# A change to a kernel

A Trainium2 kernel in Tile. Each change is traced through the code before it is run; then its result is given, and at the end why.

## The inputs

From the reference program:

~~~python
D_MODEL = 2048
BATCH = 1
SEQ = 256
DEPTH = 1
D_RNN = 2048
N_RNN_BLOCKS = 8
RNN_BLOCK = D_RNN // N_RNN_BLOCKS
CONV_WIDTH = 4
LRU_C = 8.0
N_Q_HEADS = 32
N_KV_HEADS = 4
HEAD_DIM = 64
Q_GROUP = N_Q_HEADS // N_KV_HEADS
WINDOW = 128
ATTN_BLOCK = 128
ROPE_THETA = 10000.0
D_FF = 4 * D_MODEL
RMS_EPS = 1e-6
NEG_INF = -1e30
IN_SPLITS = (D_RNN, D_RNN, N_Q_HEADS * HEAD_DIM, N_KV_HEADS * HEAD_DIM, N_KV_HEADS * HEAD_DIM, D_MODEL, D_MODEL)
IN_OFFSETS = tuple(int(o) for o in np.cumsum(IN_SPLITS)[:-1])
D_IN = int(sum(IN_SPLITS))
kernel_name = "hybrid_rglru_swa_sink_gated_block"
_drawn_inputs = setup_inputs
def setup_inputs(seed: int = 0) -> dict:
    key = jax.random.key(seed)
    ks = jax.random.split(key, 20)
    f32 = jnp.float32
    L = DEPTH
    def nrm(k, shape, scale):
        return jax.random.normal(k, shape, f32) * scale
    def gain(k):
        return 1.0 + 0.05 * jax.random.normal(k, (L, D_MODEL), f32)
    x = jax.random.normal(ks[0], (BATCH, SEQ, D_MODEL), f32)
    positions = jnp.broadcast_to(jnp.arange(SEQ, dtype=jnp.int32)[None, :], (BATCH, SEQ))
    u = jax.random.uniform(ks[9], (L, D_RNN), f32, 0.9, 0.999)
    a0 = u ** (1.0 / LRU_C)
    lru_lambda = jnp.log(a0) - jnp.log1p(-a0)
    return {
        "x": x,
        "positions": positions,
        "norm_mix_pre": gain(ks[1]),
        "w_in": nrm(ks[2], (L, D_MODEL, D_IN), D_MODEL ** -0.5),
        "conv_w": nrm(ks[3], (L, CONV_WIDTH, D_RNN), CONV_WIDTH ** -0.5),
        "conv_b": nrm(ks[4], (L, D_RNN), 0.01),
        "w_rg_a": nrm(ks[5], (L, N_RNN_BLOCKS, RNN_BLOCK, RNN_BLOCK), RNN_BLOCK ** -0.5),
        "b_rg_a": nrm(ks[6], (L, D_RNN), 0.01),
        "w_rg_x": nrm(ks[7], (L, N_RNN_BLOCKS, RNN_BLOCK, RNN_BLOCK), RNN_BLOCK ** -0.5),
        "b_rg_x": nrm(ks[8], (L, D_RNN), 0.01),
        "lru_lambda": lru_lambda,
        "attn_sinks": nrm(ks[10], (L, N_Q_HEADS), 0.5),
        "w_rnn_proj": nrm(ks[11], (L, D_RNN, D_MODEL), D_RNN ** -0.5),
        "w_attn_proj": nrm(ks[12], (L, N_Q_HEADS * HEAD_DIM, D_MODEL), (N_Q_HEADS * HEAD_DIM) ** -0.5),
        "w_out": nrm(ks[13], (L, D_MODEL, D_MODEL), D_MODEL ** -0.5),
        "norm_mix_post": gain(ks[14]),
        "norm_mlp_pre": gain(ks[15]),
        "w_mlp_up": nrm(ks[16], (L, D_MODEL, D_FF), D_MODEL ** -0.5),
        "w_mlp_down": nrm(ks[17], (L, D_FF, D_MODEL), D_FF ** -0.5),
        "norm_mlp_post": gain(ks[18]),
    }
def setup_inputs(seed=0):
    import zlib
    import numpy as np
    out = dict(_drawn_inputs(seed))
    spreads = {}
    factors = {'b_rg_a': 40.888, 'b_rg_x': 23.429, 'attn_sinks': 3.938}
    for name, (base, spread) in spreads.items():
        noise = np.random.default_rng([zlib.crc32(name.encode()), seed]).standard_normal(out[name].shape)
        drawn = base * np.exp(spread * noise) if base else spread * noise
        out[name] = __import__('jax').numpy.asarray(drawn.astype(out[name].dtype))
    for name, factor in factors.items():
        out[name] = (out[name] * factor).astype(out[name].dtype)
    return out
~~~

## The kernel

This version passes the check below. Parts that the changes do not touch are left out, as marked.

~~~python
from contextlib import ExitStack
import numpy as np
import concourse.bass as bass
import concourse.tile as tile
from concourse import mybir
from concourse.masks import make_identity
F32 = mybir.dt.float32
F32R = mybir.dt.float32r
I32 = mybir.dt.int32
AF = mybir.ActivationFunctionType
ALU = mybir.AluOpType
AX = mybir.AxisListType
P = 128
D = 2048
S = 256
TB = 2
KT = 16
NH, NKV, HD = 32, 4, 64
DFF = 8192
EPS = 1e-6
# ... lines 21 to 27 stand in the diff
    for _ in range(7):
        c = float(np.floor(rest / lsb) * lsb)
        parts.append(c)
# ... lines 31 to 36 stand in the diff
        self.raw, self.parts = {}, {}
# ... lines 38 to 49 stand in the diff
        while self.split < min(n, 2 * len(self.chunks)):
            j = self.split
            if j // 2 in self.sums:
                self.split_sums(j)
                self.split += 2
                continue
            self.load_to(j + 1)
            self.parts[j] = self.two_parts(self.raw.pop(j), j)
            self.split += 1
    def two_parts(self, src, j):
        hi = self.pool.tile([P, 1024], F32R, tag="whi", bufs=WHALF, name=f"whi{j}")
        lo = self.pool.tile([P, 1024], F32R, tag="wlo", bufs=WHALF, name=f"wlo{j}")
        self.pin(self.nc.scalar.copy(hi, src))
        self.pin(self.nc.vector.tensor_tensor(lo, src, hi.bitcast(F32), ALU.subtract))
        return hi, lo
    def split_high(self):
        j = self.split
        self.load_to(j + 1)
        hi = self.pool.tile([P, 1024], F32R, tag="whi", bufs=WHALF, name=f"whi{j}")
        self.pin(self.nc.scalar.copy(hi, self.raw[j]))
        self.split += 1
        self.high.append((j, hi))
        return hi
    def split_low(self):
        j, hi = self.high.pop(0)
        lo = self.pool.tile([P, 1024], F32R, tag="wlo", bufs=WHALF, name=f"wlo{j}")
        self.pin(self.nc.vector.tensor_tensor(lo, self.raw.pop(j), hi.bitcast(F32), ALU.subtract))
        self.parts[j] = hi, lo
    def split_sums(self, j):
# ... lines 79 to 105 stand in the diff
            self.ahead(j)
        else:
# ... lines 108 to 113 stand in the diff
        return self.parts.pop(j)
PRIO = 300
WARM = 10
AHEAD = 6
HELD_LAST = 5
R2_AT = 2
FIRST = 8
def layer(tc, x, few, kx_first, kx_rest, pos_row, gains, w_q, w_xy, w_rg, w_g, w_rp, w_ap, w_out,
          w_up, w_dn, out):
    nc = tc.nc
    ctx = ExitStack()
    enter = ctx.enter_context
    const = enter(tc.tile_pool(name="const", bufs=1))
    big = enter(tc.tile_pool(name="big", bufs=12))
    wpool = enter(tc.tile_pool(name="w", bufs=2))
    psa = enter(tc.tile_pool(name="psa", bufs=2, space=bass.MemoryType.PSUM))
    pairs = [psa, psa]
    mm = nc.tensor.matmul
    chunks = [None] * (FIRST // 2)
    for g in range(NKV):
        chunks += [w_g[16 + 4 * g + i] for i in range(4)]
        chunks += [w_q[4 * g + i] for i in range(4)]
    def xy_chunks(m):
        return [w_xy[4 * m + i] for i in range(4)] + [w_xy[16 + 4 * m + i] for i in range(4)]
    for m in range(4):
        chunks += xy_chunks(m)
        if m < 2:
            chunks += [w_ap[8 * m + i] for i in range(8)]
        if m < 3:
            chunks += [w_rg[m]]
    def four(w, n):
        return [w[4 * n + i] for i in range(4)]
    chunks += four(w_g, 0) + [w_rg[3]] + four(w_g, 1)
    for n in range(4):
        chunks += four(w_rp, n)
# ... lines 149 to 159 stand in the diff
    def flat(t):
        return t.rearrange("p a b c -> p (a b c)")
    ws = Stream(nc, wpool, chunks, lambda name: flat(unit(name, F32)), sums)
    def units(name):
        return [unit(f"{name}{i}") for i in range(4)]
    def bank(pool, name):
        return pool.tile([P, 512], F32, tag=pool.name, name=name)
    waiting = []
    def pump(n=1):
        for _ in range(n):
            while waiting:
                try:
                    next(waiting[0])
                    break
                except StopIteration:
                    waiting.pop(0)
    def pair(name):
        pool = pairs[0]
        pairs.append(pairs.pop(0))
        return pool.tile([P, 2, 2, S], F32, tag="pair" + pool.name, name=name)
    def a_pair(acts, out, prio=0):
        ps = pair("ps")
        def run(j, part, ks=range(8)):
            f, half = j // 2, j % 2
            for k in ks:
                kt = half * 8 + k
                a, w = acts[kt // 4][:, kt % 4], parts[j][part][:, k * P : k * P + P]
                if part:
# ... lines 188 to 191 left out
        at = ws.at
        parts = [ws.half()]
        run(0, 0)
        parts.append(ws.half(False))
        run(1, 0)
        pump()
        parts.append(ws.half(False))
        run(2, 0, (0,))
        run(0, 1)
        ws.ahead(at + 1)
        pump()
        run(1, 1)
        ws.ahead(at + 2)
        run(2, 1)
        parts.append(ws.half(False))
# ... lines 207 to 209 left out
        ws.ahead(at + 3)
        run(3, 0)
        pump()
        with tc.high_priority(prio) if prio else ExitStack():
            nc.scalar.copy(out, ps[:, :, 1, :])
            nc.vector.tensor_tensor(out, ps[:, :, 0, :], out, ALU.add)
    def b_step(banks, acts, kt, hi, lo, last, tbs=(0, 1)):
        a = acts[kt // 4][:, kt % 4]
        first = kt == 0
        nb = len(banks[tbs[0]])
        for tb in tbs:
            t = slice(tb * P, tb * P + P)
            for n in range(nb):
                mm(banks[tb][n], a[:, 0, t], hi[:, n * 512 : n * 512 + 512], start=first, stop=False)
            for n in range(nb):
                mm(banks[tb][n], a[:, 0, t], lo[:, n * 512 : n * 512 + 512], start=False, stop=False)
            for n in range(nb):
                mm(banks[tb][n], a[:, 1, t], hi[:, n * 512 : n * 512 + 512], start=False, stop=last)
    def b_pass512(acts, banks, every=2):
        for j in range(8):
            hi, lo = ws.half()
            for i in range(2):
                c = slice(i * 512, i * 512 + 512)
                b_step([[b] for b in banks], acts, 2 * j + i, hi[:, c], lo[:, c], 2 * j + i == KT - 1)
            if (j + 1) % every == 0:
                pump()
        return banks
    def two_banks(name):
# ... lines 238 to 243 stand in the diff
    psb = ctx_ps.enter_context(tc.tile_pool(name="psb", bufs=2, space=bass.MemoryType.PSUM))
    psm = ctx_ps.enter_context(tc.tile_pool(name="psm", bufs=2, space=bass.MemoryType.PSUM))
    def t2(name, dt=F32):
        return pa.tile([P, 512], dt, tag="t2", bufs=T2, name=name)
    x_v = x.rearrange("(t p) d -> t p d", p=P)
    def quarter(q):
        return slice(q * 512, q * 512 + 512)
    tiny = const.tile([P, 194], F32, name="tiny")
    ifr, sink = [tiny[:, a : a + 32] for a in (0, 32)]
    vec = tiny[:, 64:192].rearrange("p (a b) -> p a b", a=8)
    pos_i = tiny[:, 192:194].bitcast(I32)
    kx, at = [], 0
    for k in range(KT):
        if k % 2 == 0:
            place, at = flat(unit(f"kx{k}", F32)), 0
        n = 512 + S + (KT if k == 0 else 0)
        kx.append(place[:, at : at + n])
        at += n
        (nc.scalar if k in (1, 3) else nc.sync).dma_start(kx[k], kx_rest[k - 1] if k else kx_first)
        if k == 5:
            nc.sync.dma_start(tiny, few)
    gcol = kx[0][:, 512 + S :]
    ws.load_to(FIRST + WRAW)
    x_nat = [[t2("xq") for q in range(4)] for tb in range(TB)]
    for tb in range(TB):
# ... lines 269 to 276 left out
    sq3 = const.tile([P, TB, 5], F32, name="sq3")
# ... lines 278 to 290 left out
    hT = units("hT")
    pin = ws.pin = tc.keep_in_program_order
    def part(k):
        q, i, g, src = k // 4, k % 4, gcol[:, k : k + 1], kx[k][:, 512 : 512 + S]
        pin(nc.scalar.activation(hT[q][:, i, 0, :], src, AF.Copy, scale=g))
        pin(nc.vector.scalar_tensor_tensor(hT[q][:, i, 1, :], src, g, hT[q][:, i, 0, :].bitcast(F32), ALU.mult,
                                           ALU.subtract))
    kv = [bank(psb, f"kv{tb}") for tb in range(TB)]
    def kv_step(kt, hi, lo):
        c, src = quarter(kt % 2), kx[kt][:, 0:512]
        if kt:
            pin(nc.scalar.copy(hi[:, c], src))
        else:
            pin(nc.vector.tensor_copy(hi[:, c], src))
        part(kt)
        pin(nc.vector.tensor_tensor(lo[:, c], src, hi[:, c].bitcast(F32), ALU.subtract))
        for x, w in ((0, hi), (1, hi), (0, lo)):
            for tb in range(TB):
                pin(mm(kv[tb], hT[kt // 4][:, kt % 4, x, tb * P : tb * P + P], w[:, c],
                       start=kt == 0 and w is hi and x == 0, stop=kt == KT - 1 and w is lo))
    def squares(tb):
        for q in range(4):
            x, into = x_nat[tb][q], sq[:, 0, tb, q : q + 1]
            nc.scalar.activation(x, x, AF.Square, accum_out=into)
# ... lines 315 to 323 left out
    def angles():
        pin(nc.vector.tensor_copy(posf, pos_i))
        for tb in range(TB):
            pin(nc.vector.tensor_scalar(ang[:, tb, :], ifr, posf[:, tb : tb + 1], None, ALU.mult))
        pin(nc.vector.tensor_scalar(turns, ang, 1.0 / TWO_PI, None, ALU.mult))
        yield
        pin(nc.vector.tensor_scalar(turns, turns, 12582912.0, 12582912.0, ALU.add, ALU.subtract))
        for i, part in enumerate(two_pi_parts()):
            if i % 3 == 2:
                yield
            pin(nc.vector.scalar_tensor_tensor(ang, turns, -part, ang, ALU.mult, ALU.add))
# ... lines 335 to 343 left out
    for kt in range(KT):
        if kt % 2 == 0:
            halves = [wpool.tile([P, 1024], F32R, tag=tag, bufs=WHALF, name=f"{tag}{kt // 2}") for tag in ("whi", "wlo")]
        kv_step(kt, *halves)
        if kt > 8 and kt % 2:
            next(angle, None)
    sines()
    ws.pin = lambda i: i
    ws.ahead(ws.at - 1)
    r0, r0h = [], []
    rT = pa.tile([P, S], F32, name="rT")
    def first_norm():
        spread = t2("spread")
        for tb in range(TB):
# ... lines 358 to 360 left out
            r0.append(r)
            r0h.append(half)
# ... lines 363 to 366 left out
    def spread_r0(spread):
        pr = bank(psm, "pr")
        for tb in range(TB):
            t = slice(tb * P, tb * P + P)
            mm(pr[:, t], ones, spread[:, t], start=True, stop=True)
        nc.scalar.copy(rT, pr[:, 0:S])
    mask1 = pa.tile([P, S], F32, name="mask1")
    nc.gpsimd.memset(mask1, 0.0)
    nc.gpsimd.affine_select(out=mask1, in_=mask1, compare_op=ALU.is_gt, fill=NEG, base=0, pattern=[[1, S]],
                            channel_multiplier=-1)
    nc.gpsimd.affine_select(out=mask1, in_=mask1, compare_op=ALU.is_ge, fill=NEG, base=P, pattern=[[-1, S]],
                            channel_multiplier=1)
    mask0 = mask1[:, P:S]
    def rope(ps, tb, heads, dsts):
# ... lines 381 to 385 left out
        c3 = cc[:, tb].rearrange("p a b -> p (a b)").unsqueeze(1).to_broadcast([P, heads, HD])
        s3 = ss[:, tb].rearrange("p a b -> p (a b)").unsqueeze(1).to_broadcast([P, heads, HD])
# ... lines 388 to 393 left out
    kT = pa.tile([P, NKV, S], F32, name="kT")
    def keys_values(banks):
        yield
        squares(0)
        yield
        squares(1)
        yield
        spread = first_norm()
        turned = []
        for tb in range(TB):
# ... lines 404 to 407 left out
            turned.append(k2)
            yield
        yield
        for tb, k2 in enumerate(turned):
# ... lines 412 to 414 left out
            nc.scalar.copy(kT[:, :, tb * P : tb * P + P], ps.rearrange("p (g t) -> p g t", g=NKV))
            yield
        spread_r0(spread)
    yatt = []
    def attention(g, banks):
        qT = pa.tile([P, 4, S], F32, tag="qT", bufs=2, name=f"qT{g}")
        for tb in range(TB):
            qr = t2("qr")
            rope(banks[tb], tb, 8, [qr.rearrange("p (h d) -> p h d", h=8)])
            yield
# ... lines 425 to 427 left out
            nc.scalar.copy(qT[:, :, tb * P : tb * P + P], ps.rearrange("p (g t) -> p g t", g=4))
        yatt.append(unit(f"yatt{g}"))
        yield
        sk = sink[:, 8 * g : 8 * g + 8]
        rooms, stats, tiles = {}, {}, {}
        def scores(tb, j, both):
            w = P * (1 + tb)
            per = 512 // w
            if j == 0:
                rooms[tb] = flat(unit("s", F32)).rearrange("p (n c) -> p n c", c=512)
                stats[tb] = pa.tile([P, 4, 8], F32, tag="stat", bufs=3, name="stat")
# ... lines 439 to 446 left out
        def masked(tb, j, both):
            w = P * (1 + tb)
            per = 512 // w
            for par in range(2):
                at = par * 4 + j * per
                s3 = rooms[tb][:, at // per, :].rearrange("p (h k) -> p h k", h=per)
                mk = (mask1 if tb else mask0).unsqueeze(1).to_broadcast([P, per, w])
                nc.vector.scalar_tensor_tensor(s3, both[par].rearrange("p (h k) -> p h k", h=per), HD ** -0.5, mk,
                                               ALU.mult, ALU.add)
                nc.vector.tensor_reduce(stats[tb][:, 0, at : at + per], s3, AX.X, ALU.max)
                tiles[tb].append((s3, at))
# ... lines 458 to 463 left out
        def exponents(tb, which):
            stat = stats[tb]
            per = 512 // (P * (1 + tb))
            for k in which:
                s3, at = tiles[tb][k]
                for i in range(per):
                    c = slice(at + i, at + i + 1)
                    nc.scalar.activation(s3[:, i, :], s3[:, i, :], AF.Exp, bias=stat[:, 1, c],
                                         accum_out=stat[:, 3, c])
        def shares(tb):
# ... lines 474 to 478 left out
            for s3, at in tiles[tb]:
                nc.vector.tensor_tensor(s3, s3, stat[:, 2, at : at + per].unsqueeze(2).to_broadcast([P, per, w]),
                                        ALU.mult)
        pT = {}
        def turn_probs(tb, pars=(0, 1)):
            nk = 1 + tb
            per = 4 // nk
            if tb and 0 in pars:
                rooms["pT"] = flat(unit("pT", F32)).rearrange("p (n c) -> p n c", c=512)
            room_p = rooms["pT"] if tb else rooms[tb][:, 2:4, :]
            for par in pars:
                for kb in range(nk):
                    ps = bank(psb if last_group and tb and par else psm, "pt")
                    for h in range(4):
                        s3, at = tiles[tb][h // per * 2 + par]
                        nc.tensor.transpose(ps[:, h * P : h * P + P], s3[:, h % per, kb * P : kb * P + P], ident)
                    t = room_p[:, par * nk + kb, :]
                    nc.scalar.copy(t, ps)
                    pT[tb, par, kb] = t
        last_group = g == NKV - 1
        one = scores(0, 0, [bank(psm, "sc") for par in range(2)])
        two = scores(1, 0, [bank(psb, "sc") for par in range(2)])
        if not last_group:
            three = scores(1, 1, two_banks("sc"))
        masked(*one)
        maxima(0)
        exponents(0, (0, 1))
        yield
        masked(*two)
        yield
        if last_group:
            yield
# ... lines 511 to 514 left out
        yield
        shares(0)
        exponents(1, (1,))
        yield
        exponents(1, (2, 3))
        yield
        turn_probs(0)
        shares(1)
        yield
        yield
        turn_probs(1, (0,))
        if not last_group:
            yield
        turn_probs(1, (1,))
        yield
        if last_group:
            yield
        for tb in range(TB):
# ... lines 533 to 539 left out
            nc.scalar.copy(hi, p3)
            nc.vector.tensor_tensor(yatt[g][:, :, 1, tb * P : tb * P + P], p3, hi.bitcast(F32), ALU.subtract)
    waiting.append(keys_values(kv))
# ... lines 543 to 545 left out
    for g in range(NKV):
        m1.append(pa.tile([P, TB, 512], F32, tag="m1", bufs=4, name=f"m1{g}"))
        for tb, b in enumerate(b_pass512(hT, two_banks("g"), 1)):
            nc.scalar.activation(m1[g][:, tb], b, AF.Tanh, scale=r0h[tb])
        waiting.append(attention(g, b_pass512(hT, [bank(psb, f"q{tb}") for tb in range(TB)], 1)))
# ... lines 551 to 573 left out
    rst_i = t2("rst_i", I32)[:, 0:S]
    nc.sync.dma_start(rst_i, pos_row.partition_broadcast(P))
    rst = small("rst", [P, S])
    keep = small("keep", [P, S])
# ... lines 578 to 584 left out
    def conv(n, xc):
        p3 = wide(t2("px"))
        a_pair(hT, p3)
        nc.vector.tensor_tensor(p3, p3, rT.unsqueeze(1).to_broadcast([P, 2, S]), ALU.mult)
        x3 = wide(xc)
        for f in range(2):
# ... lines 591 to 593 left out
            for back in (1, 2, 3):
                nc.vector.scalar_tensor_tensor(x3[:, f, back:], p3[:, f, : S - back],
                                               vec[:, 3 - back, c : c + 1], x3[:, f, back:], ALU.mult, ALU.add)
        xs = pa.tile([P, 2, 2, S], F32R, tag="xs", bufs=2, name="xs")
        nc.scalar.copy(xs[:, :, 0, :], x3)
        nc.vector.tensor_tensor(xs[:, :, 1, :], x3, xs[:, :, 0, :].bitcast(F32), ALU.subtract)
        rnn[n] = [xc, xs]
    def gelu(n, th):
        py = t2("py")
        a_pair(hT, wide(py))
        nc.vector.tensor_tensor(wide(py), wide(py), rT.unsqueeze(1).to_broadcast([P, 2, S]), ALU.mult)
        u = t2("u")
        nc.scalar.activation(u, py, AF.Square)
# ... lines 607 to 609 left out
        rnn[n].append(th)
    def gates(m):
        hold = []
        for n in (2 * m, 2 * m + 1):
            hi, lo = ws.half()
            xc, xs, th = rnn.pop(n)
            room = flat(unit("room", F32))
            ga, gx, a, s = [room[:, i * 512 : i * 512 + 512] for i in range(4)]
            for gate, g in enumerate((ga, gx)):
                pg = bank(psg, "pg")
                for f in range(2):
                    for k in range(2):
                        c0 = (gate * 2 + k) * 256 + f * P
                        c = slice(c0, c0 + P)
# ... lines 624 to 626 left out
                        mm(dst, lo[:, c], xs[:, k, 0, :], start=False, stop=k == 1)
# ... lines 628 to 637 left out
            bc = [P, 2, S]
            nc.vector.tensor_tensor(wide(a), wide(a), keep.unsqueeze(1).to_broadcast(bc), ALU.mult)
            nc.vector.tensor_tensor(wide(s), wide(s), rst.unsqueeze(1).to_broadcast(bc), ALU.max)
            nc.scalar.activation(ga, a, AF.Square)
            nc.vector.scalar_tensor_tensor(s, ga, 1.0, s, ALU.add, ALU.mult)
            nc.vector.scalar_tensor_tensor(gx, gx, 1.0, xc, ALU.add, ALU.mult)
            hold.append((n, a, gx, s, th, ga))
        for n, a, gx, s, th, h in hold:
            nc.scalar.activation(s, s, AF.Sqrt, scale=0.25)
        y = unit(f"yrnn{m}")
        yrnn.append(y)
        for n, a, gx, s, th, h in hold:
            nc.vector.tensor_tensor(gx, gx, s, ALU.mult)
            for f in range(2):
                c = slice(f * S, f * S + S)
# ... lines 653 to 656 left out
            nc.scalar.copy(hi, wide(th))
            nc.vector.tensor_tensor(y[:, e : e + 2, 1, :], wide(th), hi.bitcast(F32), ALU.subtract)
    def recur(m):
        room = flat(unit("xct", F32)).rearrange("p (n c) -> p n c", c=512)
        for i in range(2):
            conv(2 * m + i, room[:, i, :])
        for i in range(2):
            gelu(2 * m + i, room[:, 2 + i, :])
    def attn_proj(n):
        for tb, b in enumerate(b_pass512(yatt, two_banks("pp"))):
            m = m1[n][:, tb]
            nc.vector.scalar_tensor_tensor(m, m, 1.0, b, ALU.add, ALU.mult)
    for m in range(4):
        recur(m)
        if m == 0:
            pump(99)
            ctx_ps.close()
            psg = ctx1.enter_context(tc.tile_pool(name="psg", bufs=2, space=bass.MemoryType.PSUM))
            pairs.append(ctx1.enter_context(tc.tile_pool(name="psa2", bufs=1, space=bass.MemoryType.PSUM)))
        if m < 2:
            for i in range(2):
                attn_proj(2 * m + i)
        if m < 3:
            gates(m)
    def g_rnn():
        gs = []
        for b in b_pass512(hT, two_banks("g")):
# ... lines 684 to 691 stand in the diff
                nc.tensor.transpose(ps[:, i * P : i * P + P], g[:, i * P : i * P + P], ident)
            p3 = ps.rearrange("p (a b) -> p a b", a=4)
            t = slice(tb * P, tb * P + P)
            hi = mixT[n][:, :, 0, t]
            nc.scalar.activation(hi, p3, AF.Copy, scale=0.5)
            nc.vector.scalar_tensor_tensor(mixT[n][:, :, 1, t], p3, 0.5, hi.bitcast(F32), ALU.mult, ALU.subtract)
# ... lines 698 to 703 stand in the diff
        while n == 3 and pairs[0] is psa:
            pairs.append(pairs.pop(0))
        for tb, b in enumerate(b_pass512(yrnn, two_banks("pp"))):
            nc.vector.scalar_tensor_tensor(gs[tb], gs[tb], 1.0, b, ALU.add, ALU.mult)
            nc.vector.tensor_tensor(gs[tb], gs[tb], m1[n][:, tb], ALU.add)
        waiting.append(merge(n, gs))
        if n < 2:
            ahead.append(g_rnn())
    pump(99)
    ctx1.close()
    pairs[:] = [psa]
# ... lines 715 to 721 stand in the diff
    x1 = po.tile([P, TB, D], F32, name="x1")
    og = po.tile([P, TB, D], F32, name="og")
    x1_away = away.tile([TB, P, D], F32, name="x1_away")
    acc_away = away.tile([TB, P, D], F32, name="acc_away")
    for tb in range(TB):
        nc.sync.dma_start(x1[:, tb, :], x_v[tb])
    gp = po.tile([P, D], F32, name="gp")
    nc.sync.dma_start(gp, gains[1].partition_broadcast(P))
    g2 = flat(unit("g2", F32))
    nc.sync.dma_start(g2, gains[2].partition_broadcast(P))
    def u2(name):
        return pb.tile([P, 512], F32, tag="u2", bufs=4, name=name)
    def o_pass(acts, banks, n_held):
        for kt in range(KT - n_held):
            hi, lo = ws.half()
            b_step(banks, acts, kt, hi, lo, False)
        return [(kt,) + ws.half(False) for kt in range(KT - n_held, KT)]
    gpg2 = flat(unit("gpg2", F32))
    for q in range(4):
        nc.vector.tensor_tensor(gpg2[:, quarter(q)], gp[:, quarter(q)], g2[:, quarter(q)], ALU.mult)
    xg = [flat(unit(f"xg{tb}", F32)) for tb in range(TB)]
    h2 = [flat(unit(f"h2{tb}", F32)) for tb in range(TB)]
    for tb in range(TB):
# ... lines 745 to 748 left out
    h2T = units("h2T")
    def square(tb, q, b):
        pin(nc.scalar.activation(u2("j"), b, AF.Square, accum_out=sq[:, 1, tb, q : q + 1]))
# ... lines 752 to 754 left out
    held = o_pass(mixT, banks, HELD)
    for tb in range(TB):
        for i in range(2):
            for kt, hi, lo in held:
                b_step({tb: [banks[tb][i]]}, mixT, kt, hi[:, quarter(i)], lo[:, quarter(i)], kt == KT - 1, (tb,))
# ... lines 760 to 765 left out
    ws.ahead(ws.at - 1)
    for tb in range(TB):
# ... lines 768 to 770 left out
    held = o_pass(mixT, banks, HELD)
    ws.split_to(ws.at + 2)
    ws.pin = pin
    def last_step(tb, i, kt, hi, lo):
        a, c = mixT[kt // 4][:, kt % 4], quarter(i)
        for x, w in ((0, hi), (0, lo), (1, hi)):
# ... lines 777 to 780 left out
    def norm(tb, between=lambda: None):
        a, b = [st[:, 4 + 2 * tb + i : 5 + 2 * tb + i] for i in range(2)]
        pin(nc.vector.tensor_reduce(a, sq[:, 1, tb, :], AX.X, ALU.add))
        pin(nc.scalar.activation(b, a, AF.Sqrt, bias=eps, scale=1.0 / D))
        between()
        pin(nc.vector.reciprocal(a, b))
        r1.append(a)
        for q in range(4 - tb):
            scaled(tb, q)
    def turned(tb, q):
        for i in range(4):
            k = 4 * q + i
            pin(nc.tensor.transpose(rooms[tb][q][:, i * P : i * P + P], h2[tb][:, k * P : k * P + P], ident))
    def high(tb, q):
        t = slice(tb * P, tb * P + P)
        p3 = rooms[tb][q].rearrange("p (a b) -> p a b", a=4)
        order["high"] = pin(nc.scalar.copy(h2T[q][:, :, 0, t], p3)).ins
    def low(tb, q):
        t = slice(tb * P, tb * P + P)
        p3 = rooms[tb][q].rearrange("p (a b) -> p a b", a=4)
        order["low"] = pin(nc.vector.tensor_tensor(h2T[q][:, :, 1, t], p3, h2T[q][:, :, 0, t].bitcast(F32),
                                                   ALU.subtract)).ins
# ... lines 803 to 808 left out
    for i in range(2):
        pin(nc.scalar.copy(og[:, 0, quarter(2 + i)], banks[0][i]))
    rooms = [[r[:, i].rearrange("p a b -> p (a b)") for r in (pair("ptr"), pair("ptr")) for i in range(2)],
# ... lines 812 to 816 left out
    halves = [ws.half(False) for j in range(2)]
    begun = [h[0] for h in halves]
    for h in range(2):
# ... lines 820 to 824 left out
        if h == 0:
            begun.append(ws.split_high())
        last_step(1, 1, *held[2 * h + 1])
        low(0, 2 * h)
        if h == 0:
            low(0, 1)
            ws.split_low()
    square(1, 3, banks[1][1])
    norm(1, lambda: low(0, 3))
    for j in range(2):
        begun.append(ws.split_high())
    up_ps = [pair("ps") for p in range(2)]
    def up_step(tb, j, k):
        t = slice(tb * P, tb * P + P)
# ... lines 839 to 842 left out
    for q, n in enumerate((26, 6, 6, 6)):
# ... lines 844 to 848 left out
        if q == 0:
            begun.append(ws.split_high())
# ... lines 851 to 854 left out
        if q == 1:
            ws.split_low()
# ... lines 857 to 862 left out
    for j in range(2):
        ws.split_low()
    ws.pin = lambda i: i
    halves += [ws.half(False) for j in range(4)]
    ws.ahead(ws.at - 1)
    for tb in range(TB):
        for i in range(2):
            q = 2 + i
            late.append((tb, q, banks[tb][i] if tb else og[:, tb, quarter(q)]))
    diag = []
    def up_pair(p, out):
        ps = up_ps[p]
        for j in range(4 * p, 4 * p + 4):
            f, half = j // 2 % 2, j % 2
            kts = range(half * 8, half * 8 + 8)
            if j < 6:
                lo = halves[j][1]
            else:
                hi, lo = ws.half()
# ... lines 882 to 884 left out
            for kt in kts:
                mm(ps[:, f, 1, :], lo[:, kt % 8 * P : kt % 8 * P + P], h2T[kt // 4][:, kt % 4, 0, :], start=False,
                   stop=kt == KT - 1)
            pump()
        with tc.high_priority(PRIO):
            nc.scalar.copy(out, ps[:, :, 1, :])
            nc.vector.tensor_tensor(out, ps[:, :, 0, :], out, ALU.add)
    def residual():
        def after():
            stack = ExitStack()
            for i in order.values():
                stack.enter_context(tc.issue_after(i))
            return stack
        for tb in range(TB):
            for q in range(4):
                c = quarter(q)
                with after():
# ... lines 902 to 906 left out
                    nc.scalar.activation(u2("j"), x1[:, tb, c], AF.Square, accum_out=sq[:, 2, tb, q : q + 1])
                nc.scalar.dma_start(x1_away[tb][:, c], x1[:, tb, c])
                yield
            with after():
                dg = pb.tile([P, P], F32, name=f"dg{tb}")
                nc.vector.tensor_scalar(dg, ident, rms(tb, 2), None, ALU.mult)
                diag.append(dg)
    waiting.append(residual())
    def spread_r2():
        pr = bank(psb, "pr")
        for tb in range(TB):
            mm(pr[:, tb * P : tb * P + P], ones, diag[tb], start=True, stop=True)
        nc.scalar.copy(r2, pr[:, 0:S])
    o_v = out.rearrange("(t p) d -> t p d", p=P)
    def evacuate(p, u, dst):
        nc.vector.scalar_tensor_tensor(wide(u), wide(u), 0.0, r2.unsqueeze(1).to_broadcast([P, 2, S]), ALU.max,
                                       ALU.mult)
        nc.scalar.activation(u, u, AF.Square)
        if p not in SEVEN:
            nc.scalar.copy(dst[:, :, 0, :], wide(u))
            nc.vector.tensor_tensor(dst[:, :, 1, :], wide(u), dst[:, :, 0, :].bitcast(F32), ALU.subtract)
            return
        e = u2("e")
        u4, e4 = [t.rearrange("p (a b) -> p a b", a=4) for t in (u, e)]
        nc.vector.tensor_tensor(e4[:, 0:2], u[:, 0:P].unsqueeze(1).to_broadcast([P, 2, P]), u4[:, 1:3], ALU.subtract)
        nc.vector.tensor_tensor(e4[:, 2], e4[:, 1], u4[:, 1], ALU.subtract)
        nc.vector.tensor_tensor(e4[:, 3], e4[:, 2], u4[:, 3], ALU.add)
        for to, of in ((dst[:, :, 0:3], u4[:, 1:4]), (dst[:, :, 3:7], e4)):
            nc.scalar.copy(to[:, 0], of)
            nc.vector.tensor_tensor(to[:, 1], of, to[:, 0].bitcast(F32), ALU.subtract)
    def product(b, a, w, begun, tail=False, shared=False):
        for i, (x, y) in enumerate(((0, 0), (0, 1), (1, 0))):
            mm(b, a[x], w[y], start=not begun and i == 0, stop=tail and i == 2, skip_group_check=shared)
    LEFT = {"P1": (0, "B11"), "Q3": (6, "B22"), "P2": (2, "B21"), "P6": (5, "T2"), "Q4": (1, "T4"), "Q5": (4, "T1"),
            "N7": (3, "T3")}
    PLACE = {(0, 0): "Q4", (0, 1): "Cs", (1, 0): "P2", (1, 1): "Q3"}
    def down(f, n, uT, held, order, finish, early, between=lambda p: None, behind=lambda: None, closing=False):
        two = [pair(f"s{i}") for i in range(2)]
        banks = {name: two[i // 2][:, i % 2].rearrange("p a b -> p (a b)")
                 for i, name in enumerate(("P1", "P6", "Q5", "N7"))}
        banks.update((name, bank(psb, f"d{name}")) for name in ("P2", "Q3", "Q4", "Cs"))
        begun = set()
        v = nc.vector
        def step(p, i, hi, lo, name, at=0, w=512, into=None):
            tb, n2 = name
            b = into or PLACE[name]
            o = 0 if into else at
            t = slice(tb * P, tb * P + P)
            c = slice(n2 * 512 + at, n2 * 512 + at + w)
            a = uT[p][:, i]
            product(banks[b][:, o : o + w], (a[:, 0, t], a[:, 1, t]), (hi[:, c], lo[:, c]), b in begun,
                    p == PAIRS - 1 and i == 1, w < 512 and not into)
            begun.add(b)
        ready = {}
# ... lines 961 to 967 stand in the diff
                if p == SEVEN[-1]:
                    for name in ((1, 0), (0, 0), (1, 1), (0, 1)):
                        ready[name] = u2("t")
                    x = ready[0, 0]
                    nc.scalar.copy(ready[1, 0], banks["P1"])
                    v.tensor_tensor(x, banks["P6"], ready[1, 0], ALU.add)
                    v.tensor_tensor(ready[1, 1], banks["Q5"], x, ALU.subtract)
                    v.tensor_tensor(x, x, banks["N7"], ALU.subtract)
                    v.tensor_tensor(ready[0, 1], ready[1, 1], banks["N7"], ALU.add)
                    early(ready)
            else:
                for i in range(2):
                    hi, lo = ws.half()
                    for name in order:
                        step(p, i, hi, lo, name)
            between(p)
        parts = []
        if closing:
            for i in range(2):
                parts.append((PAIRS - held - 1, i) + ws.half())
                for name in order[:2]:
                    step(*parts[i], name)
        first = len(parts)
        parts += [(p, i) + ws.half(False) for p in range(PAIRS - held, PAIRS) for i in range(2)]
        behind()
        begun.discard("P1")
        for k, name in enumerate(order):
            todo = parts[first if k < 2 else 0 :]
            b, t = banks[PLACE[name]], ready[name]
            if closing and k == 1:
                a, r = order[-1], slice(256, 512)
                fold = lambda: pin(v.tensor_tensor(ready[a][:, r], banks[PLACE[a]][:, r], ready[a][:, r], ALU.add))
                for e in todo:
                    step(*e, name)
                finish(name, b, t, 0, 512, fold)
            elif closing and k == 3:
                for e in todo:
                    step(*e, name, 0, 256)
                finish(name, b, t, 0, 256)
                for e in todo:
                    step(*e, name, 256, 256, "P1")
                finish(name, banks["P1"], t, 256, 256)
            else:
                for e in todo:
                    step(*e, name)
                finish(name, b, t, 0, 512)
# ... lines 1014 to 1020 stand in the diff
            if f == 0 and p < 2:
                up_pair(p, wide(u))
            else:
                a_pair(h2T, wide(u), PRIO if p == PAIRS - 1 else 0)
            full.append((p, u))
            if f == 0 and p == R2_AT:
                pump(99)
# ... lines 1028 to 1039 stand in the diff
        order = [(1, 1), (1, 0), (0, 0), (0, 1)]
        if f == 0:
            for n in range(2):
                def finish(name, b, t, *part):
                    tb, i = name
                    c = quarter(2 * n + i)
                    nc.vector.tensor_tensor(t, b, t, ALU.add)
                    nc.scalar.dma_start(acc_away[tb][:, c], t)
                down(f, n, uT, 2, order, finish, lambda ready: None)
            continue
        acc = [flat(unit(f"acc{tb}", F32)) for tb in range(TB)]
        for tb in range(TB):
            nc.scalar.dma_start(acc[tb], acc_away[tb])
        x1 = []
        def early(ready):
            for (tb, i), t in ready.items():
                nc.vector.tensor_tensor(t, t, acc[tb][:, quarter(2 * n + i)], ALU.add)
        def behind():
            for tb in range(TB):
                x1.append(flat(unit(f"x1{tb}", F32)))
                with tc.issue_after(ws.latest.ins):
                    nc.sync.dma_start(x1[tb], x1_away[tb])
        def between(p):
# ... lines 1063 to 1070 stand in the diff
            tb, i = name
            q = 2 * n + i
            c = quarter(q)
            a = acc[tb][:, c]
            if n == 0:
                nc.vector.tensor_tensor(a, b, t, ALU.add)
                nc.scalar.activation(t, a, AF.Square, accum_out=sq3[:, tb, q : q + 1])
                return
# ... lines 1079 to 1085 stand in the diff
            if at + w < 512:
                return
            if i:
                r, to = [st[:, 12 + 2 * tb + k : 13 + 2 * tb + k] for k in range(2)]
                pin(nc.vector.tensor_reduce(r, sq3[:, tb, 0 : 4 + tb], AX.X, ALU.add))
                pin(nc.scalar.activation(to, r, AF.Sqrt, bias=eps, scale=1.0 / D))
                pin(nc.vector.reciprocal(r, to))
                scaled[tb] = r
            for tb, qs in {(0, 1): ((0, (2, 0, 1, 3)),), (1, 1): ((1, (2, 0, 1, 3)),)}.get(name, ()):
                for k in qs:
                    c = quarter(k)
                    g = acc[tb][:, c] if k < 2 else last[tb, k - 2]
                    pin(nc.vector.scalar_tensor_tensor(x1[tb][:, c], g, scaled[tb], x1[tb][:, c], ALU.mult, ALU.add))
                    pin((nc.scalar if k % 2 else nc.sync).dma_start(o_v[tb][:, c], x1[tb][:, c]))
        n = 0
# ... lines 1101 to 1107 stand in the diff
    ctx.close()
def lay_out(inp):
    def a_type(w):
        k, n = w.shape
        return np.ascontiguousarray(w.reshape(KT, P, n // P, P).transpose(2, 1, 0, 3)).reshape(n // P, P, 2048)
    def b_type(w, cols):
        k, n = w.shape
        per = 2048 // cols
        t = w.reshape(k // (per * P), per, P, n // cols, cols).transpose(3, 0, 2, 1, 4)
        return np.ascontiguousarray(t).reshape(-1, P, 2048)
    def per_channel(v):
        return v.reshape(KT, P).T
    g = lambda name: np.asarray(inp[name])[0]
    w_in = g("w_in")
    xr, yr, q, kv, gg = np.split(w_in, (2048, 4096, 6144, 6656), axis=1)
    rg = np.stack([g("w_rg_a"), g("w_rg_x")])
    rg = rg.reshape(2, 4, 2, 2, P, 256).transpose(1, 4, 2, 0, 3, 5)
    conv = g("conv_w")
    vecs = [per_channel(conv[k]) for k in range(4)]
    vecs += [per_channel(g(n)) for n in ("conv_b", "b_rg_a", "b_rg_x", "lru_lambda")]
    w_dn = g("w_mlp_down")
    def down(w):
        t = b_type(w, 1024).reshape(2, PAIRS, P, 4, 512)
        for i in SEVEN:
# ... lines 1132 to 1136 left out
    x_t = np.asarray(inp["x"]).reshape(S, KT, P).transpose(1, 2, 0)
# ... lines 1138 to 1140 left out
    return {
        "x": np.asarray(inp["x"]).reshape(S, D),
# ... lines 1143 to 1146 left out
        "pos_row": pos.reshape(S),
# ... lines 1148 to 1158 left out
def kernel(**inputs):
    import concourse.bacc as bacc
    from concourse.bass_utils import run_bass_kernel_spmd
    arrays = {f"in_{n}": np.ascontiguousarray(a) for n, a in lay_out(inputs).items()}
    nc = bacc.Bacc("TRN2", target_bir_lowering=False, num_devices=1, dynamic_dma_scratch_size=1024)
    args = [nc.dram_tensor(n, a.shape, mybir.dt.from_np(a.dtype), kind="ExternalInput").ap()
            for n, a in arrays.items()]
    args.append(nc.dram_tensor("out_0", (S, D), F32, kind="ExternalOutput").ap())
# ... lines 1167 to 1169 left out
    return r.results[0]["out_0"].reshape(1, S, D)
~~~

## The check

Each version is built for the chip and then run in the instruction-level simulator with its race detector on. The run must end, and the outputs must be finite and agree with the reference within bounds. A version can fail by a data race, a semaphore race, a deadlock, NaN or inf, wrong values, a read of memory that it has not written, or a refusal by the build. The simulator fills memory that was never written with NaN and refuses most reads of bytes that still belong to an earlier tile. Tile gives a tile its slot at its first write; tiles of one tag take their slots in the order in which the code first writes them, while other ready work may be reordered; a deadlock over slots is found when the kernel is built.

## Change 1, to the kernel above

~~~diff
--- before.py
+++ after.py
@@ -21,7 +21,10 @@
 NEG = -1e30
 TWO_PI = 6.283185307179586476925286766559
 WRAW, WHALF, T2, HELD = 4, 6, 8, 4
-SEVEN = (0, 2, 4, 6, 8, 10, 12)
+SEVEN = (0, 1, 3, 4, 6, 7, 9, 10, 12)
+SUMMED = (4, 7, 10)
+SUMS_FIRST = (0, 3, 6, 9)
+APART = (6, 7, 9, 10, 12)
 PAIRS = 16
 def two_pi_parts():
     parts, lsb, rest = [], 2.0 ** -3, TWO_PI
@@ -31,6 +34,13 @@
         rest -= c
         lsb *= 2.0 ** -6
     return parts
+def right_sums(v, a, b, t):
+    l, r = slice(0, 512), slice(512, 1024)
+    one, two = t[:, 0:1024], t[:, 1024:1536]
+    v.tensor_tensor(one.rearrange("p (a b) -> p a b", a=2), b[:, l].unsqueeze(1).to_broadcast([P, 2, 512]),
+                    a.rearrange("p (a b) -> p a b", a=2), ALU.add)
+    v.tensor_tensor(b[:, l], t[:, l], a[:, r], ALU.add)
+    v.tensor_tensor(two, b[:, l], b[:, r], ALU.add)
 class Stream:
     def __init__(self, nc, pool, chunks, room, sums):
         self.nc, self.pool, self.chunks, self.room, self.sums = nc, pool, chunks, room, sums
@@ -38,12 +48,15 @@
         self.loaded = self.split = self.at = FIRST
         self.pin = lambda i: i
         self.high = []
+        self.summed, self.put_off, self.last_sums, self.now = {}, [], -1, FIRST
+        self.side = []
     def load_to(self, n):
         while self.loaded < min(n, 2 * len(self.chunks)):
             j = self.loaded
             c = slice(j % 2 * 1024, j % 2 * 1024 + 1024)
             t = self.pool.tile([P, 1024], F32, tag="wraw", bufs=WRAW, name=f"wraw{j}")
-            self.latest = self.nc.sync.dma_start(t, self.chunks[j // 2][:, c])
+            summed = j % 2 and self.summed.get(j // 2)
+            self.latest = self.nc.sync.dma_start(t, summed[1] if summed else self.chunks[j // 2][:, c])
             self.raw[j] = t
             self.loaded += 1
     def split_to(self, n):
@@ -79,27 +92,46 @@
         self.load_to(j + 2)
         v = self.nc.vector
         a, b = self.raw.pop(j), self.raw.pop(j + 1)
-        t = self.room(f"t{j}")[:, 0:1536]
-        hi, lo = [self.room(f"t{part}{j}").bitcast(F32R)[:, 0:1536] for part in ("hi", "lo")]
-        one, two, l, r = t[:, 0:1024], t[:, 1024:1536], slice(0, 512), slice(512, 1024)
-        v.tensor_tensor(one.rearrange("p (a b) -> p a b", a=2), b[:, l].unsqueeze(1).to_broadcast([P, 2, 512]),
-                        a.rearrange("p (a b) -> p a b", a=2), ALU.add)
-        v.tensor_tensor(b[:, l], t[:, l], a[:, r], ALU.add)
-        v.tensor_tensor(two, b[:, l], b[:, r], ALU.add)
-        ahi, alo = self.two_parts(a, j)
-        bhi, blo = self.two_parts(b, j + 1)
-        self.nc.scalar.copy(hi, t)
-        v.tensor_tensor(lo, t, hi.bitcast(F32), ALU.subtract)
+        summed = self.summed.get(j // 2)
+        if summed:
+            pieces = []
+            for i in range(3):
+                c = slice(i * 512, i * 512 + 512)
+                pieces.append((c, self.room("second")))
+                self.nc.gpsimd.dma_start(pieces[i][1], summed[0][:, c])
+        else:
+            t = self.sums_room("t")
+            right_sums(v, a, b, t)
+            pieces = [(slice(0, 1536), t)]
+        (ahi, alo), (bhi, blo) = self.two_parts(a, j), self.two_parts(b, j + 1)
+        l, r = slice(0, 512), slice(512, 1024)
         parts = {"B11": (ahi[:, l], alo[:, l]), "B22": (ahi[:, r], alo[:, r]), "T2": (bhi[:, l], blo[:, l]),
                  "B21": (bhi[:, r], blo[:, r])}
-        for i, name in enumerate(("T1", "T3", "T4")):
-            c = slice(i * 512, i * 512 + 512)
-            parts[name] = hi[:, c], lo[:, c]
         self.parts[j] = parts
+        def split():
+            hi, lo = [self.sums_room(n).bitcast(F32R) for n in ("thi", "tlo")]
+            for c, t in pieces:
+                self.nc.scalar.copy(hi[:, c], t)
+                v.tensor_tensor(lo[:, c], t, hi[:, c].bitcast(F32), ALU.subtract)
+            for i, name in enumerate(("T1", "T3", "T4")):
+                c = slice(i * 512, i * 512 + 512)
+                parts[name] = hi[:, c], lo[:, c]
+        self.put_off.append((self.last_sums, split))
+        self.last_sums = j
+        self.settle()
+    def settle(self):
+        while self.put_off and self.put_off[0][0] < self.now:
+            self.put_off.pop(0)[1]()
+    def begin(self):
+        self.now = self.at
+        self.settle()
+        if self.side and next(self.side[0], self) is self:
+            self.side.pop(0)
     def ahead(self, j):
         self.split_to(j + AHEAD)
         self.load_to(max(FIRST, j + WHALF) + WRAW)
     def half(self, run_ahead=True):
+        self.begin()
         j = self.at
         self.at += 1
         if run_ahead:
@@ -108,6 +140,7 @@
             self.split_to(j + 1)
         return self.parts.pop(j)
     def seven(self):
+        self.begin()
         j = self.at
         self.at += 2
         self.ahead(j)
@@ -149,11 +182,12 @@
         if n < 2:
             chunks += four(w_g, n + 2)
     chunks += [w_out[i] for i in range(16)]
-    sums = set()
+    sums, summed = set(), []
     for f in range(2):
         chunks += [w_up[32 * f + i] for i in range(32)]
         for n in range(2):
             sums.update(len(chunks) + i for i in SEVEN)
+            summed += [len(chunks) + i for i in SUMMED]
             chunks += [w_dn[(2 * f + n) * PAIRS + i] for i in range(PAIRS)]
     def unit(name, dt=F32R):
         return big.tile([P, 4, 2, S], dt, tag="U8", name=name)
@@ -238,6 +272,20 @@
         room = pair(name)
         return [room[:, tb].rearrange("p a b -> p (a b)") for tb in range(TB)]
     order = {}
+    away = enter(tc.tile_pool(name="away", bufs=1, space=bass.MemoryType.DRAM))
+    for c in summed:
+        ws.summed[c] = [away.tile([P, n], F32, name=f"away{n}{c}") for n in (1536, 1024)]
+    def sums_ahead(c, first, second, room):
+        w = flat(unit("early", F32))
+        nc.gpsimd.dma_start(w, chunks[c])
+        for _ in range(first):
+            yield
+        t = room()
+        right_sums(nc.vector, w[:, 0:1024], w[:, 1024:2048], t)
+        nc.gpsimd.dma_start(ws.summed[c][0], t)
+        nc.gpsimd.dma_start(ws.summed[c][1], w[:, 1024:2048])
+        for _ in range(second):
+            yield
     ctx1 = ExitStack()
     pa = ctx1.enter_context(tc.tile_pool(name="pa", bufs=1))
     ctx_ps = ExitStack()
@@ -684,8 +732,9 @@
             gs.append(t2("g2"))
             nc.scalar.activation(gs[-1], b, AF.Tanh, scale=r0h[len(gs) - 1])
         return gs
-    mixT = units("mixT")
+    mixT = []
     def merge(n, gs):
+        mixT.append(unit(f"mixT{n}"))
         for tb, g in enumerate(gs):
             ps = bank(psg, "ptr")
             for i in range(4):
@@ -698,6 +747,7 @@
             yield
     ahead = [g_rnn()]
     gates(3)
+    ws.side += [sums_ahead(c, 5, 4, lambda: flat(unit("early_t", F32))[:, 0:1536]) for c in summed[:6]]
     ahead.append(g_rnn())
     for n in range(4):
         gs = ahead.pop(0)
@@ -715,7 +765,6 @@
     ctx2 = ExitStack()
     pb = ctx2.enter_context(tc.tile_pool(name="pb", bufs=1))
     psb = ctx2.enter_context(tc.tile_pool(name="psb2", bufs=4, space=bass.MemoryType.PSUM))
-    away = ctx2.enter_context(tc.tile_pool(name="away", bufs=1, space=bass.MemoryType.DRAM))
     r2 = pb.tile([P, S], F32, name="r2")
     ctx3 = ExitStack()
     po = ctx3.enter_context(tc.tile_pool(name="po", bufs=1))
@@ -961,7 +1010,13 @@
         for p in range(PAIRS - held - closing):
             if p in SEVEN:
                 parts = ws.seven()
-                for name, (i, w) in LEFT.items():
+                names = list(LEFT)
+                if p in SUMS_FIRST:
+                    names.sort(key=lambda name: LEFT[name][1] not in ("T1", "T3", "T4"))
+                else:
+                    names.sort(key=lambda name: LEFT[name][1] in ("T1", "T3", "T4"))
+                for name in names:
+                    i, w = LEFT[name]
                     product(banks[name], (uT[p][:, 0, i], uT[p][:, 1, i]), parts[w], name in begun,
                             p == SEVEN[-1] and (name in ("P1", "P6", "Q5", "N7") or closing and name == PLACE[order[-1]]))
                     begun.add(name)
@@ -1014,7 +1069,9 @@
         ws.ahead(ws.at - 1)
     for f in range(2):
         uT = {}
-        rooms = [unit(f"uT{f}{i}") for i in range((PAIRS - len(SEVEN) + 1) // 2)]
+        rooms = []
+        if f:
+            ws.side += [sums_ahead(c, 9, 6, lambda: ws.sums_room("t")) for c in summed[9:]]
         full = []
         for p in range(PAIRS):
             u = u2("u")
@@ -1028,12 +1085,22 @@
                 spread_r2()
                 ctx3.close()
                 pc = ctx2.enter_context(tc.tile_pool(name="pc", bufs=1))
+                ws.room = u2
+                ws.sums_room = lambda tag: pc.tile([P, 1536], F32, tag=tag, name=tag)
+                ws.side += [sums_ahead(c, 7, 4, lambda: ws.sums_room("t")) for c in summed[6:9]]
             if f == 1 or p >= R2_AT:
                 for q, u in full:
-                    if q in SEVEN:
-                        uT[q] = pc.tile([P, 2, 7, P], F32R, tag="seven", bufs=len(SEVEN), name=f"seven{f}{q}")
+                    if q in APART:
+                        uT[q] = flat(unit(f"seven{f}{q}"))[:, 0 : 14 * P].rearrange("p (a b c) -> p a b c", a=2, b=7)
+                    elif q in SEVEN:
+                        uT[q] = pc.tile([P, 2, 7, P], F32R, tag="seven", bufs=len(SEVEN) - len(APART),
+                                        name=f"seven{f}{q}")
+                    elif q == PAIRS - 1:
+                        uT[q] = pc.tile([P, 2, 2, S], F32R, tag="plain", name=f"plain{f}")
                     else:
                         i = sum(k not in SEVEN for k in range(q))
+                        if i % 2 == 0:
+                            rooms.append(unit(f"uT{f}{i}"))
                         uT[q] = rooms[i // 2][:, 2 * (i % 2) : 2 * (i % 2) + 2]
                     evacuate(q, u, uT[q])
                 full.clear()
@@ -1063,8 +1130,8 @@
             if p < 4:
                 c = quarter(p)
                 nc.sync.dma_start(g3[:, c], gains[3][c].partition_broadcast(P))
-            if p in (3, 5, 7, 9):
-                tb, q = divmod((p - 3) // 2, 2)
+            if p in (2, 5, 8, 11):
+                tb, q = divmod(p // 3, 2)
                 c = quarter(q)
                 nc.vector.tensor_tensor(acc[tb][:, c], acc[tb][:, c], g3[:, c], ALU.mult)
         def finish(name, b, t, at, w, fold=lambda: None):
@@ -1079,7 +1146,9 @@
             p = slice(at, at + w)
             k = q + (at > 0)
             pin(nc.vector.tensor_tensor(a[:, p], b[:, 0:w], t[:, p], ALU.add))
-            pin(nc.scalar.activation(spare[:, p], a[:, p], AF.Square, accum_out=sq3[:, tb, k : k + 1]))
+            if not spare:
+                spare.append(flat(unit("spare", F32)))
+            pin(nc.scalar.activation(spare[0][:, p], a[:, p], AF.Square, accum_out=sq3[:, tb, k : k + 1]))
             pin(nc.vector.tensor_tensor(t[:, p], a[:, p], g3[:, q * 512 + at : q * 512 + at + w], ALU.mult))
             last[tb, i] = t
             fold()
@@ -1101,7 +1170,7 @@
         down(f, n, uT, 2, order, finish, early)
         n = 1
         last, scaled = {}, {}
-        spare = flat(unit("spare", F32))
+        spare = []
         g3 = flat(unit("g3", F32))
         down(f, n, uT, 2, [(0, 0), (0, 1), (1, 0), (1, 1)], finish, early, between, behind, True)
     ctx2.close()
~~~

### Trace

**Step 1. The hunks in order.**
- `SEVEN` grows from 7 to 9 entries. `SUMMED`, `SUMS_FIRST` and `APART` are new, and `right_sums` is factored out.
- `Stream` gains `summed`, `put_off`, `last_sums`, `now` and `side`. `load_to` may read a DRAM tile for an odd half.
- `split_sums` defers the T1/T3/T4 split. `begin` is called from `half` and `seven`.
- The `away` DRAM pool moves up, with 24 new tiles. `sums_ahead` uses tags `U8` and later `t`.
- `mixT` units are made lazily.
- `down` reorders the seven products.
- `uT` moves: five `APART` tiles to `U8`, four "seven" and one "plain" to `pc`, which also gets `t`, `thi`, `tlo`.
- The g3 multiplies move to p = 2, 5, 8, 11. `spare` becomes lazy.

**Step 2. Are the sums the same?** `right_sums` gives t[0:512] = b_l+a_l and t[512:1024] = b_l+a_r. It then sets b_l = t_l+a_r and two = b_l+b_r, the order of the removed lines. For a `SUMMED` chunk, `summed[1]` is `w[:, 1024:2048]` after that rewrite, so the odd raw half already holds T2 and B21, and `summed[0]` holds t. The even half still comes from the original chunk, so the seven parts have the old values.

**Step 3. Is each DRAM tile written before it is read?** One generator with 5 and 4 takes ten `next` calls, so six take 60. After `gates(3)` come 8 halves from `g_rnn`, 32 from the "pp" passes and 16 from two more `g_rnn`, 56 in all; `o_pass` adds 32. The sixth sum is issued at begin 56, long before any `w_dn` load.
`summed[6:9]` needs 3×12 = 36 begins from p = 3 on; 13 up steps give 52. `summed[9:]` needs 3×16 = 48 of the 64 in f = 1. Loads run ten halves ahead, so all writes precede reads in the code, and Tile orders the tracked DRAM tiles.

**Step 4. Do T1, T3 and T4 exist when `seven` returns?** The split of chunk j runs when the previous sums chunk's index is below `now`.
- First f0 chunk: `last_sums` is -1, so it runs at once.
- p = 1: index 0 < 2 at its begin.
- p = 4: deferred past p = 3 (6 < 8), at its own begin.
- p = 7: 12 < 14, at its own begin.
- p = 10: 18 < 20, at its own begin.
- p = 12: 20 < 22, at p = 11.

`seven` calls `self.begin()` before popping `parts`, and the closure fills that same dict. No key is missing.

**Step 5. Can single-slot `t`, `thi`, `tlo` deadlock?** Chunk 3's t is written at p = 1, in `ahead`, after `begin` has issued split(1). Chunk 6's t comes at p = 4 and its split at p = 5; chunk 9 at p = 7 and 8; chunk 12 at p = 10 and 11. Each previous t has its last reader issued before the next first write. At n = 1, `ws.ahead(ws.at - 1)` makes t for chunk 0, splits at once, then makes t for chunk 1.
`thi` for p = 1 waits for p = 0's T products, already issued. Its own T products come last because 1 is not in `SUMS_FIRST`. No cycle forms.

**Step 6. Does tag `u2` (4 slots) run out?** A summed chunk takes three "second" tiles: chunk 4 from p = 2 to 4, chunk 7 from p = 5 to 7, chunk 10 from p = 8 to 10. `ready` takes all four at p = 12, after split(10) has been issued. The next "second" comes at p = 2 of the following pass, after `finish` has issued the last uses of `ready`. `ws.room = u2` is set at p = 2 of f = 0, before any sums split.

**Step 7. Does tag `U8` (12 slots) run out?** In the RNN tail: hT 4, yrnn 4, mixT 2, one "early" and one "early_t" make 12 at begin 36. hT is finished at begin 40, before `mixT2`. Earlier "early" tiles end with DMAs that need nothing later.
In the up phase: h2T 4, three `rooms` (new at q = 2, 8, 13) and five `APART` make 12 at p = 13. The third "early" is issued at p = 9 and summed at p = 10 (f = 0), or at p = 8 and 10 (f = 1). At p = 10 the count is at most 11; its DMAs out are issued before p = 13 needs the last slot.
In f = 1: h2T is replaced by `acc` 2, then g3, 11 in all. `x1` and `spare` come after p = 12, when the `APART` tiles and two rooms have had their last read. This closes.

**Step 8. Is there space after `pc` opens?** U8: 12×8192 = 98304. Raw, high and low: 16×4096 = 65536. u2 8192, r2 1024, two dg 1024. pc: 4×7168 + 4096 + 3×6144 = 51200, against 7×7168 = 50176 before, a growth of 1024. The sum is 225280. 224 KiB less the 1024 of scratch is 228352, leaving 3072.
Visible small tiles are tiny (776, padded 800), sq3 (64 padded), ident (512) and likely `ones` (512), plus `sq`, `st`, `eps` of about 200. About 1000 bytes remain. Some small tiles are in lines left out, so the sum is not fully closed; the printed lines fit.

**Step 9. Are the new DMAs legal?** Plain F32 copies issued by GpSimd between DRAM and SBUF are allowed by the Trainium skill's DMA page. With 128 rows each engine gets eight data descriptors plus one for completion. `dynamic_dma_scratch_size=1024` is small; at 16 bytes a descriptor it gives 64 entries if that is per-partition ring space. The builder's treatment of it is not printed, and no other GpSimd DMA is printed, so this stays a residual risk.

**Step 10. PSUM flags.** `start` depends on `name not in begun`, so sorting names does not change which product opens a bank. `stop` still keys on p = 12, inside range(13) when closing.

**Step 11. g3, spare, mixT, plain.** `divmod(p // 3, 2)` gives (0,0), (0,1), (1,0), (1,1). g3 quarters 0 and 1 are loaded at p = 0 and 1, before p = 2 and 5. `spare` gets its tile before its write. `merge` generators run in order, so `mixT[n]` exists. `plain` is [P, 2, 2, S], the shape of a room slice. `lay_out` iterates `SEVEN`, so the weights follow; its body is left out.

**Step 12. Weighing.** No certain fault is found. The riskiest new access is the odd-half load from `summed[1]`, closed by the 60, 36 and 48 begin counts of step 3. Tight SBUF space and the small GpSimd descriptor scratch remain. The forecast is a pass.

Verdict before the run: it passes the check (chance of passing: 77 in 100).

### Result

The version passed the check. It also gave the right result on a Trainium2 chip.

## Why change 1 passed

A near version deadlocked:

~~~text
DeadlockException: Deadlock detected!
Tile second_8772 (needed by I-8773, InstDMACopy from kernel.py::98) is waiting for a slot of tag 'U8' of pool 'big' (bufs=12); all of that tag's slots are held by h2T0_6270, h2T1_6271, h2T2_6272, h2T3_6273, seven010_8182, seven012_8381, seven06_7762, seven07_7871, seven09_8073, uT00_7353, uT02_7974, uT04_8484.
Tile t_8963 (needed by I-8964, InstTensorTensor from kernel.py::40) is waiting for a slot of tag 't' (without tag= or offset=, a tile's tag is its name) of pool 'pc' (bufs=1); all of that tag's slots are held by t_8847.
[cut]
~~~

From that version to this one:

~~~diff
--- before.py
+++ after.py
@@ -95,9 +95,13 @@
         summed = self.summed.get(j // 2)
         if summed:
-            t = self.room("second")[:, 0:1536]
-            self.nc.gpsimd.dma_start(t, summed[0])
+            pieces = []
+            for i in range(3):
+                c = slice(i * 512, i * 512 + 512)
+                pieces.append((c, self.room("second")))
+                self.nc.gpsimd.dma_start(pieces[i][1], summed[0][:, c])
         else:
             t = self.sums_room("t")
             right_sums(v, a, b, t)
+            pieces = [(slice(0, 1536), t)]
         (ahi, alo), (bhi, blo) = self.two_parts(a, j), self.two_parts(b, j + 1)
         l, r = slice(0, 512), slice(512, 1024)
@@ -107,6 +111,7 @@
         def split():
             hi, lo = [self.sums_room(n).bitcast(F32R) for n in ("thi", "tlo")]
-            self.nc.scalar.copy(hi, t)
-            v.tensor_tensor(lo, t, hi.bitcast(F32), ALU.subtract)
+            for c, t in pieces:
+                self.nc.scalar.copy(hi[:, c], t)
+                v.tensor_tensor(lo[:, c], t, hi[:, c].bitcast(F32), ALU.subtract)
             for i, name in enumerate(("T1", "T3", "T4")):
                 c = slice(i * 512, i * 512 + 512)
@@ -1081,4 +1086,5 @@
                 ctx3.close()
                 pc = ctx2.enter_context(tc.tile_pool(name="pc", bufs=1))
+                ws.room = u2
                 ws.sums_room = lambda tag: pc.tile([P, 1536], F32, tag=tag, name=tag)
                 ws.side += [sums_ahead(c, 7, 4, lambda: ws.sums_room("t")) for c in summed[6:9]]
~~~

The weakest place is slot supply for the summed chunks. In the up phase of f = 0, tag `U8` fills exactly: four `h2T`, five `APART` tiles and three `rooms` units make 12 slots. All are needed until the second `down` pass of f = 0 has read them, because both values of n use the same `uT` and the f = 1 up steps still read `h2T`.

The near version wrote `t = self.room("second")[:, 0:1536]` while `room` still allocated a `U8` unit. Its message lists those 12 holders (`h2T0_6270` and so on, `seven06` to `seven012`, `uT00`, `uT02`, `uT04`) with `second_8772` waiting: a 13th tile, and no holder can leave first. The waiting `t_8963`, held off by `t_8847`, is likely a consequence, since later splits sit behind the stuck one.

Here `ws.room = u2`, set at p = 2 of f = 0, sends `second` to `pb`'s four-slot tag. A `u2` tile is 512 wide, so the 1536 columns become three pieces, and `split` loops over them. Three fit in four, and each trio is consumed before the next: issued at p = 2, 5, 8, split at p = 4, 7, 10. `ready` takes all four at p = 12, after the last split.

The rule, a tile waiting while live tiles hold every slot, comes from the message.

The trace in hindsight. Recounted, one detail of step 5 is false: the first `t` of n = 1 is not made by `ws.ahead(ws.at - 1)`. Counted from the pass's first half, the second `ws.half()` at p = 13 of n = 0 already calls `split_to(27 + 6)`, which takes the next pass's chunk 0 at half 32. Its split still runs at once, and `ws.ahead(ws.at - 1)` then makes only chunk 1's `t`, so the step's conclusion stands. Step 6 decided it: "`ws.room = u2` is set at p = 2 of f = 0, before any sums split", with the trios at p = 2 to 4, 5 to 7 and 8 to 10. Step 7's count of 12 at p = 13 matches the message's holder list; the trace did not join the two to say that a `U8` "second" would hang. The begin counts 60, 36 and 48 and the space sum 225280 also hold. The pass settles step 8's unseen small tiles and, for this build and run, step 9's doubt about `dynamic_dma_scratch_size=1024`; both rested partly on left-out lines or unprinted builder behaviour.

To carry over. When a change adds prefetch tiles to a kernel whose pool tag is filled by long-lived operands, count the live tiles of that tag at the moment of the new tile's first write. Check which tag a rebindable allocator such as `ws.room` uses then.
